# A change to a kernel

A Trainium2 kernel in raw Bass. Each change is traced through the code before it is run; then its result is given, and at the end why.

## The inputs

From the reference program:

~~~python
D_MODEL = 1024
BATCH = 1
SEQ = 128
DEPTH = 2
DEC_BATCH = 1
DEC_SEQ = 256
PAST_LEN = 128
GRID_W = 64
HEAD_DIM = 64
DIFF_HEADS = 4
GQA_HEADS = 8
GQA_KV_HEADS = 2
GQA_GROUP = GQA_HEADS // GQA_KV_HEADS
DIFF_WIDTH = DIFF_HEADS * 2 * HEAD_DIM
GQA_WIDTH = GQA_HEADS * HEAD_DIM
KV_WIDTH = GQA_KV_HEADS * HEAD_DIM
MIX_WIDTH = DIFF_WIDTH + GQA_WIDTH
IN_COLS = 3 * DIFF_WIDTH + GQA_WIDTH + 2 * KV_WIDTH
IN_SPLITS = (DIFF_WIDTH, 2 * DIFF_WIDTH, 3 * DIFF_WIDTH,
             3 * DIFF_WIDTH + GQA_WIDTH, 3 * DIFF_WIDTH + GQA_WIDTH + KV_WIDTH)
D_FF = 2816
N_EXPERTS = 8
TOP_K = 2
N_DENSE = (DEPTH + 1) // 2
N_MOE = DEPTH // 2
Q_BLOCK = 128
ROPE_THETA = 10000.0
EPS = 1e-6
DEEPNORM_ALPHA = (2 * DEPTH) ** 0.25
DEEPNORM_BETA = (8 * DEPTH) ** -0.25
kernel_name = "hybrid_diffusion_diffattn_gqa_moe_step"
~~~

The reference program's inputs, by name, type and shape:

~~~text
x_prompt: float32 [1, 128, 1024]
x_sample: float32 [1, 256, 1024]
cache_a_k: float32 [1, 2, 128, 4, 2, 64]
cache_a_v: float32 [1, 2, 128, 4, 128]
cache_b_k: float32 [1, 2, 128, 2, 64]
cache_b_v: float32 [1, 2, 128, 2, 64]
c: float32 [1, 1024]
c_ctx: float32 [1024]
w_ada: float32 [2, 1024, 6144]
b_ada: float32 [2, 6144]
w_in: float32 [2, 1024, 2304]
w_out: float32 [2, 1024, 1024]
diff_lambda: float32 [2, 4, 64]
diff_subln: float32 [2, 128]
qk_norm_gain: float32 [2, 2, 64]
ln_gain: float32 [2, 2, 1024]
ln_bias: float32 [2, 2, 1024]
w_ffn_gate: float32 [1, 1024, 2816]
w_ffn_up: float32 [1, 1024, 2816]
w_ffn_down: float32 [1, 2816, 1024]
w_router: float32 [1, 1024, 8]
w_moe_gate: float32 [1, 8, 1024, 2816]
w_moe_up: float32 [1, 8, 1024, 2816]
w_moe_down: float32 [1, 8, 2816, 1024]
~~~

## The kernel

This version passes the check below. Parts that the changes do not touch are left out, as marked.

~~~python
import math
from contextlib import ExitStack
import numpy as np
import concourse.bass as bass
from concourse import mybir
F32 = mybir.dt.float32
F32R = mybir.dt.float32r
I32 = mybir.dt.int32
ALU = mybir.AluOpType
ACT = mybir.ActivationFunctionType
AX = mybir.AxisListType.X
P = 128
D = 1024
KD = D // P
DEPTH = 2
NT = 3
# ... lines 17 to 23 left out
F = 2816
FC = 256
NCH = F // FC
# ... lines 27 to 32 left out
CT = 32
# ... lines 34 to 45 left out
C_PIECE = 896
# ... lines 47 to 54 left out
C_END = C_ORDER + 3 * 8
SLOTS_PADDED = 1152
FS = 512
# ... lines 58 to 177 left out
def shape_constants():
    c = np.zeros((P, C_END), np.float32)
    r = np.arange(P)
    c[:, C_ID:C_ID + P] = np.eye(P)
    c[:, C_UP:C_UP + P] = r[:, None] < r[None, :]
    c[:, C_IOTA:C_IOTA + HALF_SLOTS] = np.arange(HALF_SLOTS)
    for k, m in enumerate((P, 64, 32)):
        c[:, C_TURN + k] = r % m
    c[:, C_LEVEL:C_LEVEL + 11] = 32 * np.arange(1, 12) + 0.5
    c[:, C_ONES:C_ONES + P] = 1
    n_freq = HD // 4
    inv = np.float32(10000.0) ** (-np.arange(n_freq, dtype=np.float32) / n_freq)
    pos = np.arange(2 * P)
    ar = (pos // GRID_W).astype(np.float32)[:, None] * inv
    ac = (pos % GRID_W).astype(np.float32)[:, None] * inv
    ang = np.concatenate([ar, ar, ac, ac], axis=-1)
    sign = np.repeat(np.array([-1, 1, -1, 1], np.float32), n_freq)
    c[:, C_COS:C_COS + 2 * HD] = np.cos(ang).reshape(2, P, HD).transpose(1, 0, 2).reshape(P, -1)
    c[:, C_SIN:C_SIN + 2 * HD] = (np.sin(ang) * sign).reshape(2, P, HD).transpose(1, 0, 2).reshape(P, -1)
    for k in range(2):
# ... lines 198 to 204 stand in the diff
    c[:, C_ORDER + 2 * NE:C_ORDER + 3 * NE] = np.where(e % 2, e, 99)
    c[:, C_LOW:C_LOW + 64] = (e[None, :] < e[:, None]).reshape(-1)
    return c
def tile_of_unit(v):
    return v // 8, v % 8
def gqa_before(u):
    return u // 8 * 4 + max(0, u % 8 - 4)
PROJ_HALVES = 14
WEIGHT_PARTS = PROJ_HALVES + 3 * NCH
ACT_PARTS = 8 + 6 + NT
def ada_expands_before(j):
    return [0, 1, 2, 3, 4, 6, 8, 9, 10, 11, 12, 12][j]
def build(nc, x_prompt, x_sample, cache_a_k, cache_a_v, cache_b_k, cache_b_v, c, c_ctx, w_ada,
          b_ada, w_in, w_out, diff_lambda, diff_subln, qk_norm_gain, ln_gain, ln_bias, w_ffn_gate,
          w_ffn_up, w_ffn_down, w_router, w_moe_gate, w_moe_up, w_moe_down, consts,
          y_prompt, y_sample, new_a_k, new_a_v, new_b_k, new_b_v):
    ctx = ExitStack()
    with ctx:
# ... lines 223 to 228 left out
        def sem(name):
            return ctx.enter_context(nc.semaphore(name))
# ... lines 231 to 239 left out
        even_parts = sb_pieces([f"even_parts{g}" for g in range(17)], [2 * D] * 16 + [D], F32R, False)
        odd_parts = sb_pieces([f"odd_parts{g}" for g in range(17)], [D] + [2 * D] * 16, F32R, False)
        cache_a, gate2_rows, gu_ring, d_ring, scratch, qkv_flat = sb_pieces(PIECES, PIECE_WIDTHS, F32, False)
        _, _, gu_ring_parts, d_ring_parts, scratch_parts, qkv_flat_parts = sb_pieces(
            [f"{n}_parts" for n in PIECES], PIECE_WIDTHS, F32R, True)
        gu_ring, gu_ring_parts = [a[:, :].rearrange("p (s n) -> p s n", s=GU_SLOTS) for a in (gu_ring, gu_ring_parts)]
        d_ring, d_ring_parts = [a[:, :].rearrange("p (s n) -> p s n", s=D_SLOTS) for a in (d_ring, d_ring_parts)]
        cache_a = cache_a[:, :].rearrange("p (a d) -> p a d", a=2)
        gate2_rows = gate2_rows[:, :].rearrange("p (a d) -> p a d", a=2)
        ring_parts = ([[a[:, 0:D], a[:, D:2 * D], a[:, :]] for a in even_parts[:16]] + [[even_parts[16][:, :], odd_parts[0][:, :]]]
                      + [[a[:, 0:D], a[:, D:2 * D], a[:, :]] for a in odd_parts[1:]])
        cst, cst_parts = sb_two("cst", [P, C_END])
        x = sb("x", [P, NT, D])
        hT, hT_parts = sb_two("hT", [P, KD, TOKENS])
        qkv = qkv_flat[:, 0:NT * COLS].rearrange("p (i d) -> p i d", i=NT)
        small = sb("small", [P, 1152])
        cache_b = small[:, 0:2 * KVW].rearrange("p (a d) -> p a d", a=2)
        o, o_parts = sb_two("o", [P, NT, D])
# ... lines 258 to 263 stand in the diff
        lam_in = small[:, 512:768].rearrange("p (a d) -> p a d", a=4)
        lam_tmp = small[:, 768:896].rearrange("p (a d) -> p a d", a=2)
        lam_sum = sb("lam_sum", [P, 2])
        lam_exp = sb("lam_exp", [P, 2])
        neg_lam = sb("neg_lam", [P, 1])
        subln = small[:, 896:1024]
        qk_gain = small[:, 1024:1152].rearrange("p (a d) -> p a d", a=2)
        smax = sb("smax", [P, 2, 2])
        nbias = sb("nbias", [P, 2, 2])
        rsum = sb("rsum", [P, 4, 2])
        rinv = sb("rinv", [P, 4, 2])
        rlam = sb("rlam", [P, 1])
        var_in = sb("var_in", [P, 8])
        rstd = sb("rstd", [P, 8])
        neg_half = sb("neg_half", [P, 8])
        stats = sb("stats", [P, 2, 6])
        mv = sb("mv", [P, 2])
        mv_end = sb("mv_end", [P, NT, 2])
# ... lines 282 to 295 left out
        size = sb("size", [P, NE])
        groups = sb("groups", [P, NE])
        base = sb("base", [P, NE])
        stacked = sb("stacked", [P, 4, NE])
        ordered = sb("ordered", [P, 4, NE + 2])
        padded = sb("padded", [P, NE])
        row_base = sb("row_base", [P, 2, NE])
        row_of = sb("row_of", [P, NT, NE])
        row_f = sb("row_f", [P, 2, NT])
        row_gate = sb("row_gate", [P, 2, NT])
        row_at = sb("row_at", [P, 2, NT], I32)
        wanted = sb("wanted", [P, 2, NE])
        ahead_of = sb("ahead_of", [P, 2, NE])
        counted = sb("counted", [P, 4])
        alone = sb("alone", [P, 2, NE])
        leads = sb("leads", [P, NE])
        table_f = sb("table_f", [P, 7, TABLE])
        last_slot = sb("last_slot", [P, 3, NT])
        gate_late = sb("gate_late", [P, NT])
        sched = sb("sched", [P, 7 * TABLE], I32)
        squares, squares_parts = sb_two("squares", [P, 1024])
        qT = scratch[:, 0:3072].rearrange("p (h t) -> p h t", h=8)
        kT = scratch[:, 3072:5632].rearrange("p (h t) -> p h t", h=5)
        prob = scratch[:, 5632:7168].rearrange("p (s c k) -> p s c k", s=2, c=2)
        proj_w_hi = d_ring_parts
        out_w_hi = scratch_parts[:, 0:2048]
        proj_in_hi = scratch_parts[:, 5632:8704].rearrange("p (k t) -> p k t", k=KD)
        pT = scratch[:, 7168:8704].rearrange("p (s c k) -> p s c k", s=2, c=2)
        hid_e = cst[:, C_IOTA:C_IOTA + 512].rearrange("p (s f) -> p s f", s=2)
        hidT_e = cst[:, C_COS:C_COS + 512].rearrange("p (s f) -> p s f", s=2)
        sil = scratch[:, 6528:7040].rearrange("p (s f) -> p s f", s=2)
        hid = scratch[:, 7040:7552].rearrange("p (s f) -> p s f", s=2)
        hidT = scratch[:, 7552:8064].rearrange("p (s f t) -> p s f t", s=2, f=2)
        hidT_hi = scratch_parts[:, 7552:8064].rearrange("p (s f t) -> p s f t", s=2, f=2)
        hidT_lo = scratch_parts[:, 8064:8576].rearrange("p (s f t) -> p s f t", s=2, f=2)
        o_flat = o[:, :, :].rearrange("p i d -> p (i d)")
        ffn_in_hi = o_parts[:, :, :].rearrange("p i d -> p (i d)").rearrange("p (k t) -> p k t", k=KD)
        ln_par = o_flat[:, 0:2 * D].rearrange("p (a d) -> p a d", a=2)
        mixed = o_flat[:, 2 * D:3 * D]
        early_rows = small[:, 0:D]
        hT_hi = o_parts[:, :, :].rearrange("p i d -> p (i d)")[:, 0:2 * D].rearrange("p (k t) -> p k t", k=KD)
        hidT_hi_e = cst_parts[:, C_COS:C_COS + 512].rearrange("p (s f) -> p s f", s=2)
        hidT_lo_e = [cst_parts[:, C_UP:C_UP + 256], pairs_parts[:, :, :].rearrange("p a q -> p (a q)")[:, 0:256]]
# ... lines 339 to 345 left out
        before = small[:, 7 * NE * NE:8 * NE * NE].rearrange("p (a e) -> p a e", a=NE)
        rope_a = o_flat[:, 0:512]
        rope_b = o_flat[:, 512:1024]
        ffn_w_hi = [qkv_flat_parts[:, 0:6144], scratch_parts[:, 0:6144]]
        hi_slots = ([o_parts[:, 2, :], ada_rows_parts[:, :], squares_parts[:, :]]
                    + [qkv_flat_parts[:, 4096 + D * j:4096 + D * j + D] for j in range(4)])
        first_pick = o_flat[:, 0:NT * P].rearrange("p (i t) -> p i t", i=NT)
        h_rows = qkv_flat[:, 4096:4096 + NT * D].rearrange("p (i d) -> p i d", i=NT)
        y_sb = qkv_flat[:, 4096:4096 + HELD * D].rearrange("p (b d) -> p b d", b=HELD)
        y_ctx, y_cond = y_sb, hT[:, :, :].rearrange("p k t -> p (k t)").rearrange("p (b d) -> p b d", b=3)
        numbers = pairs[:, :, :].rearrange("p a q -> p (a q)")[:, 256:256 + P]
        by_token = cst[:, C_IOTA:C_IOTA + NT * P]
        by_slot = small[:, :].rearrange("p (b t) -> p b t", b=3)
        h_table = nc.dram_tensor("h_table", (SLOTS_PADDED, D), F32, kind="Internal").ap()
        x_kept = nc.dram_tensor("x_kept", (P, NT * D), F32, kind="Internal").ap()
        y_rows = nc.dram_tensor("y_rows", (ROWS_MAX + 4 * P, D), F32, kind="Internal").ap()
        ps = ctx.enter_context(nc.psum_tensor("ps", [P, 8, 512], F32))
        ident = cst[:, C_ID:C_ID + P]
# ... lines 364 to 369 stand in the diff
        d_landed = [sem(f"d_landed{k}") for k in range(D_SLOTS)]
        stored = sem("stored")
        dve_step = sem("dve_step")
        silu_done = sem("silu_done")
        pads_cleared = sem("pads_cleared")
        ada_mm = sem("ada_mm")
        ada_row_copied = sem("ada_row_copied")
        ada_expanded = sem("ada_expanded")
        ada_exp_copied = sem("ada_exp_copied")
        x_ready = sem("x_ready")
        xT_mm = sem("xT_mm")
        hT_act = sem("hT_act")
        hT_dve = sem("hT_dve")
        qkv_mm = sem("qkv_mm")
        qkv_copied = sem("qkv_copied")
        post_done = sem("post_done")
        var_ready = sem("var_ready")
# ... lines 387 to 470 left out
        DENSE = NT * NCH
        for l in range(DEPTH):
# ... lines 473 to 482 left out
            if l == 0:
                for ch in range(NCH):
# ... lines 485 to 492 left out
        first_gu = {0: 0, 1: 19 + NCH}
# ... lines 494 to 520 left out
        def piece_bank(l, j):
            return [0, 1, 7, 6][j] if l and j < 4 else 7
# ... lines 523 to 563 left out
        def _(sp):
# ... lines 565 to 568 left out
            for k, ((kind, src, w), release) in enumerate(gu_plan):
# ... lines 570 to 577 left out
                else:
                    load_chunk(slot, w_ffn_gate[0], w_ffn_up[0], src)
                    for ch in ([] if src == 0 else [src - 1] if src < NCH - 1 else [src - 1, src]):
# ... lines 581 to 586 left out
            def load_granule(experts, pos):
# ... lines 588 to 596 left out
                else:
                    for f in range(2):
                        r0 = FS * sc + FC * q + P * f
                        sp.dma_start(half_view(ring, pos, f), w_moe_down[0, e][r0:r0 + P, :]).then_inc(landed, 16)
# ... lines 601 to 614 left out
            sp.wait_ge(ada_expanded, 32)
# ... lines 616 to 639 left out
        def _(pool):
# ... lines 641 to 643 left out
                    n_rstd[0] += 1
                    pool.wait_ge(var_ready, n_rstd[0])
                    pool.tensor_tensor(rstd[:, 0:width], var_in[:, 0:width], neg_half[:, 0:width],
                                       ALU.pow).then_inc(rstd_ready, 1)
            def load_params(l):
                src = [(lam_in[:, :, :], diff_lambda[l].rearrange("a d -> (a d)").partition_broadcast(P)
                        .rearrange("p (a d) -> p a d", a=4)),
                       (subln[:, :], diff_subln[l].partition_broadcast(P)),
                       (qk_gain[:, :, :], qk_norm_gain[l].rearrange("a d -> (a d)").partition_broadcast(P)
                        .rearrange("p (a d) -> p a d", a=2)),
                       (cache_a[:, 0, :], cache_a_k[0, l].rearrange("t h c d -> t (h c d)")),
                       (cache_a[:, 1, :], cache_a_v[0, l].rearrange("t h d -> t (h d)")),
                       (cache_b[:, 0, :], cache_b_k[0, l].rearrange("t h d -> t (h d)")),
                       (cache_b[:, 1, :], cache_b_v[0, l].rearrange("t h d -> t (h d)"))]
                for dst, s in src:
                    pool.dma_start(dst, s).then_inc(params_loaded, 16)
            def load_ln(l, which):
# ... lines 661 to 672 stand in the diff
            pool.dma_start(w_rt[:, :, :], w_router[0].rearrange("(k p) e -> p k e", p=P)).then_inc(router_loaded, 16)
            for l in range(DEPTH):
                if l == 0:
                    load_params(0)
                rstds(3, 8)
                rstds(3, 2)
                pool.wait_ge(post_done, 10 * l + 10)
                pool.wait_ge(qkv_copied, 15 * l + 15)
                pool.dma_start(new_a_k[0, l].rearrange("t h c d -> t (h c d)"), qkv[:, 0, AK:AV]).then_inc(stored, 16)
                pool.dma_start(new_a_v[0, l].rearrange("t h d -> t (h d)"), qkv[:, 0, AV:BQ]).then_inc(stored, 16)
                pool.dma_start(new_b_k[0, l].rearrange("t h d -> t (h d)"), qkv[:, 0, BK:BV]).then_inc(stored, 16)
                pool.dma_start(new_b_v[0, l].rearrange("t h d -> t (h d)"), qkv[:, 0, BV:COLS]).then_inc(stored, 16)
                rstds(3, 4)
                pool.wait_ge(oT_mm, 6 * l + 6)
                load_ln(l, 0)
                rstds(3, 1)
# ... lines 689 to 695 stand in the diff
                    for r0 in range(0, SLOTS_PADDED, P):
                        pool.dma_start(h_table[r0:r0 + P, :].rearrange("r (c f) -> r c f", f=P),
                                       cst[:, C_ONES:C_ONES + P].unsqueeze(1).broadcast_to([P, KD, P])
                                       ).then_inc(table_cleared, 16)
                    for r0 in range(0, ROWS_MAX, P):
                        tall = min(P, ROWS_MAX - r0)
                        pool.dma_start(y_rows[r0:r0 + tall, :].rearrange("r (c f) -> r c f", f=P),
                                       cst[0:tall, C_ONES:C_ONES + P].unsqueeze(1).broadcast_to([tall, KD, P])
                                       ).then_inc(rows_cleared, 16)
                    rstds(3, 1)
            pool.dma_start(x_kept, x[:, :, :].rearrange("p i d -> p (i d)")).then_inc(x_stored, 16)
            pool.wait_ge(table_cleared, 16 * (SLOTS_PADDED // P))
            pool.wait_ge(slots_ready, 1)
            for i, n in ((2, 4), (0, 6), (1, 6)):
                pool.wait_ge(hTok_copied, n)
                for a in range(2):
                    pool.indirect_dma_start(h_table[:, :], bass.IndirectOffsetOnAxis(ap=slot_at[:, i, a:a + 1], axis=0),
# ... lines 713 to 740 left out
        def _(act):
            def copy_ada_row(l, j):
                a = 12 * l + j
                act.wait_ge(ada_mm, a + 1)
                if j >= 10:
                    dst = gate2_rows[:, j - 10, :]
                    if l:
                        act.wait_ge(ada_expanded, 16)
                else:
                    dst = ada_row[:, :]
                    if a:
                        act.wait_ge(ada_expanded, 16 * l + ada_expands_before(j))
                act.activation(dst, ps[:, piece_bank(l, j), :], ACT.Copy).then_inc(ada_row_copied, 1)
            def split_proj_weight(l, h):
# ... lines 755 to 765 left out
                act.activation(hi, value, ACT.Copy).then_inc(weight_hi, 1)
            def split_ffn_weight(q):
# ... lines 768 to 778 left out
                act.activation(hi, value, ACT.Copy).then_inc(weight_hi, 1)
            def copy_columns(j):
                act.wait_ge(ada_expanded, 16 + j + 1)
                act.activation(mod[:, j // 2, 4 * (j % 2):4 * (j % 2) + 4, :],
                               ps[:, piece_bank(1, j), 0:8].rearrange("p (k a) -> p k a", a=2), ACT.Identity,
                               bias=cst[:, C_ONES:C_ONES + 1] if j >= 2 else 0.0).then_inc(ada_exp_copied, 1)
            def modulate_tile(l, i):
# ... lines 786 to 795 left out
                act.activation(hi[:, :, P * i:P * i + P], hT[:, :, P * i:P * i + P], ACT.Copy).then_inc(input_hi, 1)
            def modulate(l, which):
                h = l
                hi = None if which else proj_in_hi
                for kc in range(KD):
                    if kc % 2:
                        if hi is not None:
                            act.wait_ge(hT_dve, 4 * h + kc // 2 + 1)
                            act.activation(hi[:, kc, :], hT[:, kc, :], ACT.Copy).then_inc(input_hi, 1)
# ... lines 805 to 813 left out
                    if hi is not None:
                        act.wait_ge(hT_act, 4 * h + kc // 2 + 1)
                        act.activation(hi[:, kc, :], hT[:, kc, :], ACT.Copy).then_inc(input_hi, 1)
            def copy_qkv(l, place):
                n = ORDER[place]
                c0, w = PIECE_COLS[n]
                for i in range(NT):
# ... lines 821 to 826 left out
                    act.activation(dst, src, ACT.Copy).then_inc(qkv_copied, 1)
            def copy_qt(l, gs):
                for g in gs:
# ... lines 830 to 836 left out
                    act.activation(dst, ps[:, 4 + g % 4, 0:P * m].rearrange("p (h t) -> p h t", h=m),
                                   ACT.Copy).then_inc(qt_copied, 1)
# ... lines 839 to 850 left out
            def copy_pT(l, v):
# ... lines 852 to 857 left out
                cc = 1 if pr >= 4 else 0
                act.activation(pT[:, v % 2, cc, 0:nk], ps[:, 4 + cc, 0:nk], ACT.Copy).then_inc(pT_act, 1)
            def copy_second_gate(l):
                for k in range(12, 16):
                    act.wait_ge(ada_expanded, 16 * l + k + 1)
                    if k == 12:
                        act.wait_ge(var_ready, 15 * l + 12)
                    k4 = k % 4
                    act.activation(gate[:, k4 % 2, 512 * (k4 // 2):512 * (k4 // 2) + 512],
                                   ps[:, 6 + k % 2 if l else k4, :], ACT.Copy).then_inc(ada_exp_copied, 1)
            def copy_hiddenT(s, k, w):
                act.wait_ge(hidT_mm, s + 1)
                dst = (hidT_hi if w == FC else hidT)[:, k % 2, :, :].rearrange("p f t -> p (f t)")[:, 0:w]
                act.activation(dst, ps[:, 6 + k % 2, 0:w], ACT.Copy).then_inc(hidT_copied, 1)
            def silu(s, k, w):
                act.wait_ge(gu_mm, s + 1)
                act.activation(sil[:, k % 2, 0:w], ps[:, 6 + k % 2, 0:w], ACT.Silu).then_inc(sil_ready, 1)
# ... lines 875 to 882 stand in the diff
                split_proj_weight(l, 1)
                if l == 0:
                    modulate(l, 0)
                else:
                    for i in range(NT):
                        modulate_tile(1, i)
                split_proj_weight(l, 2)
                act.wait_ge(params_loaded, 112 * (l + 1))
                act.wait_ge(lam_sums, l + 1)
                act.activation(lam_exp[:, :], lam_sum[:, :], ACT.Exp).then_inc(lam_exps, 1)
                if l:
                    act.wait_ge(stored, 64)
                for n, gs in enumerate(QT_AFTER):
                    if 2 * n + 3 < 10:
                        split_proj_weight(l, 2 * n + 3)
                    if 2 * n + 4 < 10:
                        split_proj_weight(l, 2 * n + 4)
# ... lines 900 to 912 left out
                for i in range(NT):
                    for hf in range(2):
                        act.wait_ge(oT_mm, 6 * l + 2 * i + hf + 1)
                        act.activation(proj_in_hi[:, 4 * hf:4 * hf + 4, P * i:P * i + P],
                                       ps[:, 2 * i + hf, :].rearrange("p (k t) -> p k t", k=4),
                                       ACT.Copy).then_inc(input_hi, 1)
                if l == 0:
                    act.wait_ge(stored, 64)
                    split_ffn_weight(0)
                    split_ffn_weight(1)
                    modulate_tile(0, 0)
                    modulate_tile(0, 1)
                copy_second_gate(l)
                if l:
                    modulate(l, 1)
                else:
                    silu(0, 0, FC)
                    split_ffn_weight(2)
                    for s in range(1, DENSE + 1):
                        copy_hiddenT(s - 1, s - 1, FC)
                        if s == 1:
                            modulate_tile(0, 2)
                        for q in parts_at(s):
# ... lines 936 to 941 stand in the diff
                        copy_columns(j)
                        if j < 3:
                            copy_ada_row(1, j + 1)
            act.wait_ge(stored, 128)
            for n, k in enumerate(HALF_ORDER):
                act.wait_ge(hTok_mm, n + 1)
                act.activation(h_rows[:, k // 2, 512 * (k % 2):512 * (k % 2) + 512], ps[:, 1 + k, :],
                               ACT.Copy).then_inc(hTok_copied, 1)
                if n == 1:
                    act.wait_ge(top_ready, 1)
                    act.activation(expo[:, :, :], expo[:, :, :], ACT.Exp).then_inc(expo_ready, 1)
            def load_row_block(at, tall, p0, i):
                act.dma_start(x[p0:p0 + tall, i, :], h_table[at, :]).then_inc(rows_landed, 16)
            def next_rows(t):
                base, rest, part = [act.value_load(sched[0:1, bass.ds(t + at, 1)], min_val=0, max_val=SLOTS_PADDED - w)
                                    for at, w in ((T_BASE, P), (T_REST, WIDEST - P), (T_PART, TOKENS - WIDEST))]
                load_row_block(bass.ds(base, P), P, 0, 0)
# ... lines 959 to 961 left out
            def base_columns(n):
                act.wait_ge(base_turned, n)
                act.activation(hT[:, 0:4, 0:P], ps[:, 6, :].rearrange("p (k t) -> p k t", k=4), ACT.Copy).then_inc(base_act, 1)
# ... lines 965 to 974 left out
            def expert(t, ng, tail, partner):
# ... lines 976 to 988 left out
                def copy_turned(k):
# ... lines 990 to 993 left out
                    act.activation(dst[:, k % 2, 0:n], ps[:, 6 + k % 2, 0:n], ACT.Copy).then_inc(
# ... lines 995 to 998 left out
                def split_high(i):
# ... lines 1000 to 1007 left out
                    act.activation(hi_slots[i % HI_SLOTS].rearrange("p (q f) -> p q f", q=4), raw, ACT.Copy).then_inc(
# ... lines 1009 to 1052 left out
                for n, k in enumerate(sorted(ends)):
# ... lines 1054 to 1057 left out
                    if kind == 0:
                        ins = act.activation(y_sb[:, b, 0:512], ps[:, bank, :], ACT.Copy)
                    elif kind == 2:
                        ins = act.activation(y_sb[0:64, b, 0:512], ps[0:64, bank, :], ACT.Copy)
                    else:
                        ins = act.activation(y_sb[0:32, b, 0:256], ps[0:32, bank, 0:256], ACT.Copy)
# ... lines 1064 to 1077 left out
                else:
                    with act.If(t < NE - 1):
                        store_rows()
                    with act.If(t == NE - 1):
                        for b in range(len(blocks)):
                            act.wait_ge(pick_turned, b + 1)
                            act.activation(by_slot[:, b, :], ps[:, 6 + b % 2, 0:NT * P], ACT.Copy).then_inc(pick_by_slot, 1)
            def first_silu(t, variant):
                with act.If(variant > 1):
                    act.wait_ge(rest_turned, t + 1)
                    for q in range(2):
                        ins = act.activation(hT[:, 0:4, P + P * q:2 * P + P * q],
                                             ps[:, 2 * q, :].rearrange("p (k t) -> p k t", k=4), ACT.Copy)
# ... lines 1091 to 1095 left out
                    act.activation(hT_hi, hT[:, :, 0:2 * P], ACT.Copy).then_inc(hT_hi_ready, 1)
# ... lines 1097 to 1104 left out
        def _(dve):
# ... lines 1106 to 1116 left out
            def copy_expansion(l, k):
                dve.wait_ge(ada_expanded, 16 * l + k + 1)
# ... lines 1119 to 1129 left out
            def weight_rest(value, lo, hi):
                n_weight[0] += 1
                dve.wait_ge(weight_hi, n_weight[0])
                dve.tensor_tensor(lo, value, hi.bitcast(F32), ALU.subtract).then_inc(weight_lo, 1)
            def input_rest(dst, value, hi):
                n_input[0] += 1
                dve.wait_ge(input_hi, n_input[0])
                dve.tensor_tensor(dst, value, hi.bitcast(F32), ALU.subtract).then_inc(input_lo, 1)
# ... lines 1138 to 1156 left out
            def rope(i, c0, heads):
# ... lines 1158 to 1162 left out
                cos = cst[:, C_COS + HD * (i - 1):C_COS + HD * i].unsqueeze(1).broadcast_to([P, heads, HD])
                sin = cst[:, C_SIN + HD * (i - 1):C_SIN + HD * i].rearrange("p (a s d) -> p a s d", a=2, s=2)
# ... lines 1165 to 1194 left out
            def lam(l):
# ... lines 1196 to 1202 left out
                link(dve.tensor_tensor(neg_lam[:, :], lam_exp[:, 1:2], lam_exp[:, 0:1], ALU.subtract))
# ... lines 1204 to 1271 left out
            def residual(l, which, source, waits, between=lambda i: None, meanwhile=lambda i: None,
# ... lines 1273 to 1278 left out
                for i in tiles:
# ... lines 1280 to 1287 left out
                    for a in range(2):
                        ins = dve.bn_stats(stats[:, a, :], x[:, i, 512 * a:512 * a + 512])
                    link(ins)
                    link(dve.bn_aggr(mv[:, :], stats[:, :, :]))
                    rstd_of(1, 1.0, mv[:, 1:2], lambda: meanwhile(i))
                    link(dve.tensor_scalar(x[:, i, :], x[:, i, :], mv[:, 0:1], rstd[:, 0:1],
                                           ALU.subtract, ALU.mult))
                    link(dve.tensor_tensor(x[:, i, :], x[:, i, :], gain, ALU.mult))
                    dve.tensor_tensor(x[:, i, :], x[:, i, :], bias, ALU.add).then_inc(x_ready, 1)
                    dve.wait_ge(x_ready, 3 * e + i + 1)
                    between(i)
            def dense_norm(tiles):
                residual(0, 1, lambda i: ps[:, 2 * i:2 * i + 2, :],
                         lambda i: dve.wait_ge(tile_done, i + 1) if i < NT - 1 else dve.wait_ge(chunk_done, NCH),
                         tiles=tiles)
            def ffn_mul(s, k, w):
                dve.wait_ge(sil_ready, s + 1)
                dve.tensor_tensor(hid[:, k % 2, 0:w], sil[:, k % 2, 0:w], ps[:, 6 + k % 2, w:2 * w],
# ... lines 1306 to 1311 stand in the diff
                    for k in range(4):
                        copy_expansion(l, k)
                weight_rest(*proj_half(l, 0)[1:])
                if l:
                    tile_rest(1, 0)
                weight_rest(*proj_half(l, 1)[1:])
                if l == 0:
                    modulate(l, 0)
                else:
                    tile_rest(1, 1)
                    tile_rest(1, 2)
                weight_rest(*proj_half(l, 2)[1:])
                lam(l)
                weight_rest(*proj_half(l, 3)[1:])
                weight_rest(*proj_half(l, 4)[1:])
                for i in range(NT):
                    post(l, 3, i)
                    weight_rest(*proj_half(l, 5 + i)[1:])
# ... lines 1330 to 1361 left out
                    weight_rest(*ffn_part(1))
                residual(l, 0, lambda i: ps[:, 2 * i:2 * i + 2, :],
                         lambda i: dve.wait_ge(out_mm, 6 * l + 2 * i + 2),
                         lambda i: tile_rest(0, 0) if l == 0 and i == 1 else None,
                         lambda i: tile_rest(0, 1) if l == 0 and i == 2 else None)
                if l:
                    modulate(l, 1)
                else:
                    ffn_mul(0, 0, FC)
                    weight_rest(*ffn_part(2))
                    for s in range(1, DENSE + 1):
                        if s:
                            dve.wait_ge(hidT_copied, s)
                            b = (s - 1) % 2
                            dve.tensor_tensor(hidT_lo[:, b, :, :],
                                              ps[:, 6 + b, 0:FC].rearrange("p (f t) -> p f t", f=2),
                                              hidT_hi[:, b, :, :].bitcast(F32), ALU.subtract).then_inc(hidT_rest, 1)
                        if s == 1:
# ... lines 1380 to 1385 stand in the diff
                            ffn_mul(s, s, FC)
                    dense_norm([1, 2])
            dve.wait_ge(logit_mm, 1)
            link(dve.tensor_copy(logit[:, :, :], ps[:, 0:NT, 0:NE]))
            link(dve.tensor_reduce(top[:, :], logit[:, :, :], AX, ALU.max))
            dve.tensor_tensor(expo[:, :, :], logit[:, :, :], top[:, :].unsqueeze(2).broadcast_to([P, NT, NE]),
                              ALU.subtract).then_inc(top_ready, 1)
            pr3 = pair[:, :].rearrange("p (i e f) -> p i e f", i=NT, e=NE)
            pr4 = pair2[:, :].rearrange("p (i e f) -> p i e f", i=NT, e=NE)
            for i in range(NT):
                other = logit[:, i, :].unsqueeze(1).broadcast_to([P, NE, NE])
                own = logit[:, i, :].unsqueeze(2).broadcast_to([P, NE, NE])
                dve.tensor_tensor(pr3[:, i], other, own, ALU.is_gt)
                ins = dve.tensor_tensor(pr4[:, i], other, own, ALU.is_equal)
            link(ins)
            low = cst[:, C_LOW:C_LOW + 64]
            link(dve.tensor_tensor(pair2[:, :].rearrange("p (i q) -> p i q", i=NT),
# ... lines 1403 to 1420 left out
            link(dve.tensor_tensor(levels, ps[:, 0, 64:64 + NE].unsqueeze(2).broadcast_to([P, NE, 11]),
                                   cst[:, C_LEVEL:C_LEVEL + 11].unsqueeze(1).broadcast_to([P, NE, 11]), ALU.is_gt))
# ... lines 1423 to 1435 left out
            link(dve.tensor_tensor(where[:, :, 0:1], where[:, :, 0:1], where[:, :, 1:2], ALU.subtract))
            link(dve.tensor_scalar(where[:, :, 0:2], where[:, :, 0:2], -1.0, None, ALU.add))
            dve.tensor_copy(slot_at[:, :, :], where[:, :, 0:2]).then_inc(slots_ready, 1)
            iota = cst[:, C_IOTA:C_IOTA + P]
# ... lines 1440 to 1446 left out
            some = cst[:, C_ORDER:C_ORDER + NE]
            order_of = cst[:, C_ORDER + NE:C_ORDER + 2 * NE]
            odd_turn = cst[:, C_ORDER + 2 * NE:C_ORDER + 3 * NE]
# ... lines 1450 to 1479 left out
            link(dve.tensor_tensor(rest, some, large, ALU.subtract))
            dve.tensor_scalar(counted[:, 3:4], counted[:, 2:3], 2.0, 1.0, ALU.mult, ALU.add)
            link(dve.tensor_tensor(rest, rest, little, ALU.subtract))
# ... lines 1483 to 1508 left out
            dve.tensor_tensor(odd_f[:, 0:NE], expert_t[:, 1:NE + 1], expert_t[:, 0:NE], ALU.subtract)
# ... lines 1510 to 1515 left out
            link(dve.tensor_tensor(before[:, 0, :], base_t[:, 1:NE + 1], part_f[:, 0:NE], ALU.subtract))
# ... lines 1517 to 1520 left out
            link(dve.tensor_tensor(odd_f[:, 1:NE], odd_f[:, 1:NE], alone[:, 0, 0:NE - 1], ALU.subtract))
            dve.tensor_copy(sched[:, :], table_f[:, :, :].rearrange("p a n -> p (a n)")).then_inc(sched_ready, 1)
            link(dve.tensor_tensor(row_base[:, 0, :], stacked[:, 1, :], base[:, :], ALU.subtract))
# ... lines 1524 to 1529 left out
            dve.tensor_tensor(row_f[:, 0, :], row_f[:, 0, :], row_f[:, 1, :], ALU.subtract)
# ... lines 1531 to 1534 left out
            link(dve.tensor_tensor(gates[:, :, :], gates[:, :, :], is_last, ALU.subtract))
# ... lines 1536 to 1542 left out
            for b in range(3):
                ins = dve.tensor_scalar(last_slot[:, b, :], row_f[:, 1, :], rows_f[:, NE - 1:NE], float(-P * b),
                                        ALU.subtract, ALU.add)
# ... lines 1546 to 1576 left out
            def expert(t, ng, tail, partner):
# ... lines 1578 to 1586 left out
                def split_low(i):
# ... lines 1588 to 1597 left out
                    dve.tensor_tensor(low, raw, hi_slots[i % HI_SLOTS].rearrange("p (q f) -> p q f", q=4).bitcast(F32),
                                      ALU.subtract).then_inc(
# ... lines 1600 to 1602 left out
                def turned_rest(k):
                    n = step_shape(steps[k][2], 0)[1]
                    dve.wait_ge(hidT_copied, s0 + (k + 1))
                    dve.tensor_tensor(hidT_lo_e[k % 2][:, 0:n], ps[:, 6 + k % 2, 0:n],
                                      hidT_hi_e[:, k % 2, 0:n].bitcast(F32), ALU.subtract).then_inc(
                                          hidT_rest, 1 if k != in_parts[-1] else 1 + turns * RESTS - len(in_parts))
                if subs:
                    dve.wait_ge(hT_hi_ready, t + 1)
                    dve.wait_ge(gu_mm, s0 + 1)
                    dve.tensor_tensor(hT_parts[:, :, 0:P * ng], hT[:, :, 0:P * ng], hT_hi[:, :, 0:P * ng].bitcast(F32),
                                      ALU.subtract).then_inc(hT_lo_ready, turns)
# ... lines 1614 to 1705 left out
            gain_and_bias(2)
            shift_of(0)
            gain_and_bias(0)
        @block.tensor
        def _(pe):
            def ada_rows(l, j, k, chunks=range(KD)):
                a = 12 * l + j
                if chunks[0] == 0:
                    pe.wait_ge(gu_landed[gu_slot[k]], gu_value[k])
                    if l and j < 2:
                        pe.wait_ge(var_ready, 13)
                    elif l and j < 4:
                        pe.wait_ge(hidT_rest, DENSE)
                    elif a:
                        pe.wait_ge(ada_row_copied, a)
                        pe.wait_ge(ada_exp_copied, 16 * l + ada_expands_before(j))
                w = piece_view(k)
                for kc in chunks:
                    g = CT * (kc % 4)
# ... lines 1725 to 1731 stand in the diff
                    j = k if k < 4 else k - 2
                    pe.wait_ge(ada_row_copied, 12 * l + j + 1)
                    for q in range(4):
                        ins = pe.matmul(ps[:, piece_bank(l, j), 2 * q:2 * q + 2], ada_row[:, P * q:P * q + P],
                                        cst[:, C_PART:C_PART + 2], start=True, stop=True)
                else:
                    half, cd = k % 4 // 2, k % 2
                    if k < 8:
                        pe.wait_ge(ada_row_copied, 12 * l + 4 + half + 1)
                        row = ada_row[:, :]
                    else:
                        pe.wait_ge(ada_row_copied, 12 * l + 12)
                        row = gate2_rows[:, half, :]
                    if k < 12 or l:
                        pe.wait_ge(ada_exp_copied, 16 * l + (k if k < 13 else k - 1))
                    ins = pe.matmul(ps[:, 7 if k < 12 else 6 + k % 2 if l else k % 4, :], cst[:, C_SEL + P * cd:C_SEL + P * cd + P], row,
                                    start=True, stop=True)
                ins.then_inc(ada_expanded, 1)
# ... lines 1750 to 1883 left out
                    ins.then_inc(gu_mm, 1)
            def turn_hidden(s, k):
                pe.wait_ge(hid_ready, s + 1)
                for f in range(2):
                    ins = pe.transpose(ps[:, 6 + k % 2, P * f:P * f + P], hid[:, k % 2, P * f:P * f + P], ident)
                ins.then_inc(hidT_mm, 1)
            def down(s):
                ch, i = divmod(s, NT)
                lo, hi = [w.rearrange("p (f n) -> p f n", f=2) for w in ffn_part(3 * ch + 2)[1:]]
                pe.wait_ge(hidT_rest, s + 1)
                for n in range(2):
                    c = slice(512 * n, 512 * n + 512)
                    for f in range(2):
                        ins = split_products(ps[:, 2 * i + n, :], hidT_hi[:, s % 2, f, :], hidT_lo[:, s % 2, f, :],
                                             hi[:, f, c], lo[:, f, c], ch == 0 and f == 0, ch == NCH - 1 and f == 1)
                return ins
            pe.wait_ge(silu_done, 1)
            pe.wait_ge(first_loaded, 48)
# ... lines 1902 to 1908 stand in the diff
                    turn_x(l, 0)
                    pe.wait_ge(input_lo, 8)
                else:
                    for i in range(NT):
                        turn_x_tile(1, i)
                pe.wait_ge(params_loaded, 112 * (l + 1))
                for n, gs in enumerate(QT_AFTER):
                    project(l, n)
                    turn_qk(l, gs)
                pe.wait_ge(qkv_copied, 15 * l + 15)
                pe.wait_ge(qt_copied, NGROUPS * (l + 1))
                scores(l, 0)
                for v in range(UNITS + 2):
                    q, r = divmod(v, 3)
                    if v + 1 < UNITS:
                        scores(l, v + 1)
                    if q < 2 and r == 1:
# ... lines 1926 to 1963 left out
                if l == 0:
                    for s in range(DENSE + 1):
                        ch, i = divmod(s, NT)
                        if s < DENSE:
                            if i == 0:
                                pe.wait_ge(weight_lo, PROJ_HALVES + 3 * ch + 2)
                            if s >= 2:
                                pe.wait_ge(hidT_rest, s - 1)
                            if s < NT:
                                pe.wait_ge(input_lo, 14 + s + 1)
                            gate_up(s, 0)
                        if s == 0:
                            pe.wait_ge(modulated, 2)
                            for k in range(12, 16):
                                ada_expand(l, k)
                        if s:
                            turn_hidden(s - 1, s - 1)
                        if s == 1:
                            turn_x_tile(0, 2)
# ... lines 1983 to 1989 stand in the diff
                            ada_rows(1, 1, first_gu[1] + 1)
                        if s == 1:
                            pe.wait_ge(ada_exp_copied, 16)
                        if s == 2:
                            pe.wait_ge(modulated, 3)
                        if s:
                            pc, pi = divmod(s - 1, NT)
                            if pi == 0:
                                pe.wait_ge(weight_lo, PROJ_HALVES + 3 * pc + 3)
                            ins = down(s - 1)
                            if pi == NT - 1:
                                ins.then_inc(chunk_done, 1)
                            elif pc == NCH - 1:
                                ins.then_inc(tile_done, 1)
                    ada_expand(1, 1)
                    ada_rows(1, 2, first_gu[1] + 2)
                    ada_rows(1, 3, first_gu[1] + 3)
# ... lines 2007 to 2016 left out
            for i in range(NT):
                for b in range(i):
                    pe.matmul(ps[:, 0, 32 + NE * i:32 + NE * i + NE], cst[:, C_ONES:C_ONES + P], chosen[:, b, :],
                              start=(b == 0), stop=False)
                pe.matmul(ps[:, 0, 32 + NE * i:32 + NE * i + NE], cst[:, C_UP:C_UP + P], chosen[:, i, :],
                          start=(i == 0), stop=True)
            for i in range(NT):
                ins = pe.matmul(ps[:, 0, 64:64 + NE], cst[:, C_ONES:C_ONES + P], chosen[:, i, :],
# ... lines 2025 to 2324 left out
_INS = ["x_prompt", "x_sample", "cache_a_k", "cache_a_v", "cache_b_k", "cache_b_v", "c", "c_ctx", "w_ada",
        "b_ada", "w_in", "w_out", "diff_lambda", "diff_subln", "qk_norm_gain", "ln_gain", "ln_bias",
# ... lines 2327 to 2344 left out
~~~

## The check

Each version is built for the chip and then run in the instruction-level simulator with its race detector on. The run must end, and the outputs must be finite and agree with the reference within bounds. A version can fail by a data race, a semaphore race, a deadlock, NaN or inf, wrong values, a read of memory that it has not written, or a refusal by the build. The simulator fills memory that was never written with NaN and refuses most reads of bytes that still belong to an earlier tile.

## Change 1, to the kernel above

~~~diff
--- before.py
+++ after.py
@@ -198,7 +198,7 @@
         c[k::CT, C_SEL + k * P:C_SEL + (k + 1) * P] = 1
         c[k::CT, C_PART + k] = 1
     for j in range(12):
-        c[j, C_PIECE + 2 * j:C_PIECE + 2 * j + 2] = 1
+        c[[j, 32 + j], C_PIECE + 2 * j:C_PIECE + 2 * j + 2] = 1
     e = np.arange(NE)
     c[:, C_ORDER:C_ORDER + NE] = e >= 1
     c[:, C_ORDER + NE:C_ORDER + 2 * NE] = e
@@ -258,6 +258,7 @@
         gate = sb("gate", [P, 2, D])
         ada_rows_two, ada_rows_parts = sb_two("ada_rows_two", [P, 1024])
         ada_row, bada = ada_rows_two[:, 0:512], ada_rows_two[:, 512:1024]
+        ada_row_hi, bada_parts = ada_rows_parts[:, 0:512], ada_rows_parts[:, 512:1024]
         mod = sb("mod", [P, 4, KD, 2])
         cond_raw = sb("cond_raw", [P, 2, KD])
         cond = small[:, 256:512].rearrange("p (k c) -> p k c", k=KD)
@@ -364,6 +365,8 @@
         first_loaded = sem("first_loaded")
         cond_loaded = sem("cond_loaded")
         bada_loaded = sem("bada_loaded")
+        bias_hi = sem("bias_hi")
+        bias_lo = sem("bias_lo")
         params_loaded = sem("params_loaded")
         ln_loaded = sem("ln_loaded")
         gu_landed = [sem(f"gu_landed{k}") for k in range(GU_SLOTS)]
@@ -661,12 +664,15 @@
                 dst = ln_rows(2 * l + which)
                 pool.dma_start(dst[0], ln_gain[l, which].partition_broadcast(P)).then_inc(ln_loaded, 16)
                 pool.dma_start(dst[1], ln_bias[l, which].partition_broadcast(P)).then_inc(ln_loaded, 16)
+            def load_bias(l):
+                for r0 in (0, 32):
+                    pool.dma_start(bada[r0:r0 + 12, :], b_ada[l].rearrange("(j n) -> j n", n=512)).then_inc(bada_loaded, 16)
             pool.memset(cond[:, :, :], 0.0).then_inc(pads_cleared, 1)
             pool.memset(bada[:, :], 0.0).then_inc(pads_cleared, 1)
             pool.dma_start(cond_raw[:, 0, :], c_ctx.rearrange("(p k) -> p k", k=KD)).then_inc(cond_loaded, 16)
             pool.dma_start(cond_raw[:, 1, :], c[0].rearrange("(p k) -> p k", k=KD)).then_inc(cond_loaded, 16)
             pool.wait_ge(pads_cleared, 2)
-            pool.dma_start(bada[0:12, :], b_ada[0].rearrange("(j n) -> j n", n=512)).then_inc(bada_loaded, 16)
+            load_bias(0)
             pool.dma_start(cst[:, :], consts).then_inc(first_loaded, 16)
             pool.dma_start(x[:, 0, :], x_prompt[0]).then_inc(first_loaded, 16)
             pool.dma_start(x[:, 1:3, :], x_sample[0].rearrange("(i p) d -> p i d", p=P)).then_inc(first_loaded, 16)
@@ -689,7 +695,7 @@
                 pool.wait_ge(x_ready, 6 * l + 3)
                 if l == 0:
                     pool.wait_ge(ada_mm, 12)
-                    pool.dma_start(bada[0:12, :], b_ada[1].rearrange("(j n) -> j n", n=512)).then_inc(bada_loaded, 16)
+                    load_bias(1)
                     pool.wait_ge(ada_expanded, 16)
                     load_ln(0, 1)
                     load_params(1)
@@ -875,8 +881,15 @@
             act.wait_ge(cond_loaded, 32)
             act.wait_ge(pads_cleared, 2)
             act.activation(cond[:, :, 0:2], cond_raw[:, :, :].rearrange("p a k -> p k a"), ACT.Silu).then_inc(silu_done, 1)
+            def split_bias(l):
+                act.wait_ge(bada_loaded, 32 * l + 32)
+                if l:
+                    act.wait_ge(ada_expanded, 12)
+                act.activation(ada_row_hi[32:64, :], bada[32:64, :], ACT.Copy)
+                act.activation(bada_parts[0:32, :], bada[0:32, :], ACT.Copy).then_inc(bias_hi, 1)
             for l in range(DEPTH):
                 if l == 0:
+                    split_bias(0)
                     for j in range(4):
                         copy_ada_row(l, j)
                 split_proj_weight(l, 0)
@@ -936,6 +949,8 @@
                             split_ffn_weight(q)
                         if s < DENSE:
                             silu(s, s, FC)
+                        if s == NT * (NCH - 2):
+                            split_bias(1)
                         if s == DENSE - 1:
                             copy_ada_row(1, 0)
                     for j in range(4):
@@ -1306,6 +1321,11 @@
                                   ALU.mult).then_inc(hid_ready, 1)
             link(dve.memset(neg_half[:, :], -0.5))
             link(dve.memset(var_in[:, :], 1.0))
+            def bias_rest(l):
+                dve.wait_ge(bias_hi, l + 1)
+                dve.tensor_tensor(bada_parts[32:64, :], bada[32:64, :], ada_row_hi[32:64, :].bitcast(F32),
+                                  ALU.subtract).then_inc(bias_lo, 1)
+            bias_rest(0)
             dve.wait_ge(first_loaded, 48)
             for l in range(DEPTH):
                 if l == 0:
@@ -1380,6 +1400,8 @@
                             tile_rest(0, 2)
                         for q in parts_at(s):
                             weight_rest(*ffn_part(q))
+                        if s == NT * (NCH - 2):
+                            bias_rest(1)
                         if s == DENSE - 1:
                             dense_norm([0])
                         if s < DENSE:
@@ -1725,7 +1747,7 @@
                     pe.matmul(ps[g:g + CT, piece_bank(l, j), :], cond[:, kc, :], w[:, kc, :], start=(kc < 4),
                               stop=(kc >= 4 and kc < KD - 1))
                 if chunks[-1] == KD - 1:
-                    pe.matmul(ps[3 * CT:3 * CT + 2, piece_bank(l, j), :], cst[:, C_PIECE + 2 * j:C_PIECE + 2 * j + 2], bada[:, :],
+                    pe.matmul(ps[0 * CT:0 * CT + 2, piece_bank(l, j), :], cst_parts[0:64, C_PIECE + 2 * j:C_PIECE + 2 * j + 2], bada_parts[0:64, :],
                               start=False, stop=True).then_inc(ada_mm, 1)
             def ada_expand(l, k):
                 if k < 4 or 8 <= k < 12:
@@ -1902,7 +1924,7 @@
             for l in range(DEPTH):
                 k0 = first_gu[l]
                 if l == 0:
-                    pe.wait_ge(bada_loaded, 16)
+                    pe.wait_ge(bias_lo, 1)
                     for j in range(4):
                         ada_rows(l, j, k0 + j)
                         ada_expand(l, j)
@@ -1983,7 +2005,7 @@
                         if s < DENSE:
                             gate_up(s, 1)
                         if s == DENSE - 1:
-                            pe.wait_ge(bada_loaded, 32)
+                            pe.wait_ge(bias_lo, 2)
                             ada_rows(1, 0, first_gu[1])
                         if s == DENSE:
                             ada_expand(1, 0)
~~~

### Trace

1. Hunks in order.
 - `shape_constants`: row `32 + j` of piece column pair `j` also becomes 1.
 - New views `ada_row_hi`, `bada_parts`: the F32R names of `ada_row` and `bada`.
 - Semaphores `bias_hi`, `bias_lo`.
 - Pool: `load_bias(l)` makes two 12-row DMAs, at partitions 0 and 32, 32 counts per layer. It replaces both single loads.
 - ACT: `split_bias(0)` before the first `copy_ada_row`; `split_bias(1)` at s == NT * (NCH - 2) = 27.
 - DVE: `bias_rest(0)` ahead of `first_loaded`; `bias_rest(1)` at s = 27.
 - PE: the bias matmul becomes 64 rows of F32R, into `ps[0:2]` instead of `ps[96:98]`; the two `bada_loaded` waits become `bias_lo` 1 and 2.

2. Arithmetic. Old: row j of `bada` selected by column pair j. New: rows j and 32+j. Rows 0..31 hold `bada` rounded to F32R (hi). Rows 32..63 hold `bada - hi`, where hi is the rounded copy made in `ada_row_hi[32:64, :]`. Both halves load the same 12 bias rows, so the product is hi + lo of bias row j. For j = 11, rows 11 and 43 are used; columns 918 and 919 lie inside the same 24-column region as before. Pairs do not overlap, as row 32+j belongs to j alone.

3. Does the bias reach the same result from `ps[0:2]`? The constants `c[k::CT, C_SEL ...] = 1` and `c[k::CT, C_PART + k] = 1` sum rows k, k+32, k+64, k+96. A bias in rows 0 and 1 enters the sums for k = 0 and k = 1 just as rows 96 and 97 did. Equal.

4. Accumulation bits. kc = 0 writes quadrant 0 with start, kc = 4 adds with stop true, kc = 5 and 6 close quadrants 1 and 2, and kc = 7 in quadrant 3 has stop false. The bias then adds to quadrant 0 after its stop, and quadrant 3 never gets a stop. Does that lose data? The Trainium skill's PSUM page says `last_mm` has no observable effect and a matmul without `first_mm` adds where the bit is set; bits are kept per quadrant and column. kc = 1, 2 and 3 start in other quadrants, so they do not clear quadrant 0. All 512 columns of quadrant 0 were written by kc = 0, so the bias adds. ACT reads the bank only after `ada_mm`, whose increment sits on this last matmul; the TensorE page says matmuls complete in program order, so all eight earlier ones are finished. Whether a builder would object to the missing stop is not shown on any printed line.

5. Operand legality. Both matmul operands are F32R, both start at partition 0 with 64 rows. The stationary has 2 columns, the moving 512, the output 512 fp32 in one bank. The PSUM page notes that float32r matmuls force the whole col_grp; output at partition 0 suits that, where 96 would not.
 ACT operands start at 32 in and out, then 0 in and out. The DVE subtraction starts at 32 for both inputs, so the different-quadrant hazard is absent.

6. Who wrote the bytes read? `bada` is cleared by `pool.memset(bada[:, :], 0.0)`, and `pool.wait_ge(pads_cleared, 2)` precedes `load_bias(0)`. Rows 12..31 and 44..63 are therefore zero: the ACT copy rewrites 0, and DVE forms 0 - 0. No NaN enters the 64-row product.
 `bada_parts` is written under that name by ACT (0:32) and DVE (32:64) over all 64 rows.
 `cst_parts` at C_PIECE is never written under that name; its bytes come through `cst[:, :]` from the DMA counted by `first_loaded`, which PE awaits at 48. The shared address rests on `sb_two`, whose body is left out; its use here (`hidT_hi_e` beside `hidT_e`) is as a paired view. Values are 0 and 1, exact in any rounding. A builder rule on unrounded F32R sources cannot be settled from the printed lines.

7. Layer 0 order. Pool raises `bada_loaded` to 32 with two DMAs; ACT awaits exactly 32, the full sum, so no partial count passes. ACT writes `ada_row_hi`, then `bada_parts[0:32]` with `bias_hi` 1. The first activation has no increment; the PSUM page calls ScalarE's queue strict FIFO, and the passing code likewise increments only on the last of a pair (`ins` in `first_silu`). DVE awaits `bias_hi` 1, raises `bias_lo` 1; PE awaits that. DVE needs no own `bada_loaded` wait, since `bias_hi` follows it.
 Does ACT overwrite `ada_row` while DVE still reads rows 32..63? `copy_ada_row(0, 0)` awaits `ada_mm` 1, which PE raises only after `bias_lo` 1. Closed.

8. Reload. `load_bias(1)` rewrites rows 0..11 and 32..43 after `pool.wait_ge(ada_mm, 12)`, the twelfth bias matmul of layer 0. That covers the ACT and DVE accesses through `bias_lo`. Rows 44..63 still hold zero. `bada_loaded` ends at 64 = 32 * 1 + 32.

9. Layer 1 split at s = 27. ACT overwrites `ada_row` rows 32..63. Its layer-0 readers are expansions k = 0..11 (k = 12..15 read `gate2_rows`); `act.wait_ge(ada_expanded, 12)` covers them all. Later, `copy_ada_row(1, 0)` at s = 32 awaits `ada_mm` 13, behind PE's `bias_lo` 2, so the DVE read is over. PE's wait at s = 32 comes after s = 27 on both producers.

10. Deadlock at s = 27? ACT does `copy_hiddenT(26)`, weight splits, `silu(27)`, then `split_bias(1)`. DVE does the hidden rest for 26, weight rests, `bias_rest(1)`, then `ffn_mul(27)`. `silu(27)` needs `gu_mm` 28; gate_up(27) needs `hidT_rest` 26 and the chunk-9 weight parts, and PE's `turn_hidden(26)` needs `hid_ready` 27 from `ffn_mul(26)`. None needs DVE work after `bias_rest(1)`, and DVE would next await `sil_ready` 28 from that same silu anyway. The left-out `parts_at` order is unaltered.
 Pool's load waits on `x_ready` 3 and `ada_mm` 12, both earlier than the FFN; `ada_expanded` 12 likewise, since the s = 0 expansions are already k = 12..15. At start, ACT, DVE and PE wait in a line on Pool with no return edge.

11. Other users. `ada_rows_parts` also serves `hi_slots`, in the experts, after layer 1's rows are consumed as before. `C_PIECE` in `cst` is read before the expert phase. Space grows by no tensor.

12. Weighing. No order, value or count fault was found. The riskiest new access is the F32R read of `cst_parts` and `bada_parts` into a quadrant already marked stop; its data order is closed by `pe.wait_ge(first_loaded, 48)` and the two `bias_lo` waits, and its sum by the `k::CT` selectors. A refusal, over F32R provenance or the group flags, is the leftover risk. The forecast is a pass.

Verdict before the run: it passes the check (chance of passing: 76 in 100).

### Result

The version read memory that it had not written, or went out of bounds.

~~~text
RuntimeError: Attempt to read data for sbuf tensor cst_parts (id: 54) accessed memory that's potentially conflicting with
  - cst (line 226, 
~~~

## Trying a fix

The message, cut after `cst (line 226, `, refuses a read through `cst_parts` of bytes held by `cst`. The bias matmul's new stationary operand does this: only the DMA into `cst[:, :]` wrote its columns at `C_PIECE`. An F32R producer must write rows 0..63 of the 24 columns before `bias_lo` 1; an in-place ACT copy ahead of `split_bias(0)` needs no space.

The same slip waits in layer 1. Layer 0 leaves rows 12..31 and 44..63 under `bada_parts`, `load_bias(1)` rewrites only 12 rows at 0 and 32, yet `split_bias(1)` and `bias_rest(1)` read 32 rows of `bada`. They must take 12; the rest stays zero under `bada_parts`. The stop flags still fit the old quadrant: kc = 4 closes quadrant 0 before the bias, and kc = 7 leaves quadrant 3 open.

~~~diff
--- before.py
+++ after.py
@@ -886,8 +886,11 @@
                 if l:
                     act.wait_ge(ada_expanded, 12)
-                act.activation(ada_row_hi[32:64, :], bada[32:64, :], ACT.Copy)
-                act.activation(bada_parts[0:32, :], bada[0:32, :], ACT.Copy).then_inc(bias_hi, 1)
+                n = 12 if l else 32
+                act.activation(ada_row_hi[32:32 + n, :], bada[32:32 + n, :], ACT.Copy)
+                act.activation(bada_parts[0:n, :], bada[0:n, :], ACT.Copy).then_inc(bias_hi, 1)
             for l in range(DEPTH):
                 if l == 0:
+                    act.wait_ge(first_loaded, 48)
+                    act.activation(cst_parts[0:64, C_PIECE:C_PIECE + 24], cst[0:64, C_PIECE:C_PIECE + 24], ACT.Copy)
                     split_bias(0)
                     for j in range(4):
@@ -1324,5 +1327,6 @@
             def bias_rest(l):
                 dve.wait_ge(bias_hi, l + 1)
-                dve.tensor_tensor(bada_parts[32:64, :], bada[32:64, :], ada_row_hi[32:64, :].bitcast(F32),
+                n = 12 if l else 32
+                dve.tensor_tensor(bada_parts[32:32 + n, :], bada[32:32 + n, :], ada_row_hi[32:32 + n, :].bitcast(F32),
                                   ALU.subtract).then_inc(bias_lo, 1)
             bias_rest(0)
@@ -1746,5 +1750,5 @@
                     g = CT * (kc % 4)
                     pe.matmul(ps[g:g + CT, piece_bank(l, j), :], cond[:, kc, :], w[:, kc, :], start=(kc < 4),
-                              stop=(kc >= 4 and kc < KD - 1))
+                              stop=(kc > 4))
                 if chunks[-1] == KD - 1:
                     pe.matmul(ps[0 * CT:0 * CT + 2, piece_bank(l, j), :], cst_parts[0:64, C_PIECE + 2 * j:C_PIECE + 2 * j + 2], bada_parts[0:64, :],
~~~

The selector now has an F32R writer, and PE reaches it through `bias_hi` and `bias_lo`. Pool's three loads up to `first_loaded` 48 await nothing from ACT, so the new wait closes no cycle. Layer 1 reads under `bada` only reloaded rows, and counts stay unchanged. The remaining risks are a left-out reader of those 24 columns under `cst`, and a rule on mixing F32 and F32R in one accumulation. Both seem less likely than a pass. Chance of passing: 77 in 100.

The patched version passed the check.

The run confirms that the patched version passes; it was not run on a chip. The bytes and sums stay the same; the patch quiets the name check and moves the stops to fit the bias's quadrant. ACT now also waits for `consts` and `x` before `split_bias(0)`. "They must take 12" is too strong: rewriting all rows under `bada` would also serve. No run tested the 12-row hunks or `stop=(kc > 4)` alone.

## Why change 1 failed

The deciding rule comes from the check: most reads through one name are refused while the bytes belong to another. Before the change the same operand was `cst[:, C_PIECE + 2 * j:...]`, the name the DMA had written.

For this read only the checker objects. The wait order is sound, `pe.wait_ge(first_loaded, 48)` stands before the reads, and the values are 0 and 1, which rounding leaves unchanged. No chip run settles it.

The trace in hindsight. Step 6 stood at the fault. It said that `cst_parts` at `C_PIECE` "is never written under that name", then let it go because the two names share an address and the values are exact. The task's check refuses most reads of bytes that belong to another tensor, whatever their value. The printed code showed the habit: ACT fills `hT_hi`, an `o_parts` view, with `act.activation(hT_hi, hT[:, :, 0:2 * P], ACT.Copy)` before DVE reads it.

Step 8 has the same gap. "Rows 44..63 still hold zero" is true of the values but leaves open under which name they were last written. A second refusal in layer 1 is likely, but no run showed it. The patched version avoids it by reading only the reloaded rows in layer 1.

Step 12 listed the remaining risk as a refusal over F32R provenance or the group flags and overlooked this read rule.

To carry over. When a change makes an operand read through a second, F32R name of a buffer, find the instructions that write all of those rows and columns under that name first, and check that partial reloads return every row later read under the old name.
